# Decode attention on the tensor engine: full-array transposes and spread for maxima and new-key probabilities, regrouped value products

A Trainium2 kernel in raw Bass, reviewed for correctness before it was run.

## The reference

~~~python
import jax, jax.numpy as jnp
from jax import lax
import numpy as np
D_MODEL = 1024
BATCH = 1
SEQ = 1024
DEPTH = 1
DEC_BATCH = 8
DEC_SEQ = 4
PAST_LEN = 4096
PAGE_SIZE = 128
N_HEADS = 8
QK_NOPE = 64
QK_ROPE = 32
V_DIM = 64
Q_LORA = 384
KV_LORA = 256
CONV_DIM = 512
CONV_WIDTH = 31
D_FF = 2816
N_MEM = 256
MEM_HEADS = 4
MEM_HEAD_DIM = D_MODEL // MEM_HEADS
ROPE_BASE = 10000.0
EPS = 1e-6
QUERY_BLOCK = 128
NEG_INF = -1e30
ATTN_SCALE = (QK_NOPE + QK_ROPE) ** -0.5
MEM_SCALE = MEM_HEAD_DIM ** -0.5
D_IN = Q_LORA + KV_LORA + QK_ROPE + 2 * CONV_DIM
D_MIX = N_HEADS * V_DIM + CONV_DIM
kernel_name = 'hymba_mla_conformer_macaron_decoder_step'
def rmsnorm(x, g):
    xf = x.astype(jnp.float32)
    y = xf * lax.rsqrt(jnp.mean(xf * xf, axis=-1, keepdims=True) + EPS)
    return (y * g.astype(jnp.float32)).astype(x.dtype)
def layernorm(x, g, b):
    xf = x.astype(jnp.float32)
    mu = jnp.mean(xf, axis=-1, keepdims=True)
    var = jnp.mean(jnp.square(xf - mu), axis=-1, keepdims=True)
    y = (xf - mu) * lax.rsqrt(var + EPS) * g.astype(jnp.float32) + b.astype(jnp.float32)
    return y.astype(x.dtype)
def rope(x, pos):
    half = QK_ROPE // 2
    inv = ROPE_BASE ** (-jnp.arange(half, dtype=jnp.float32) / half)
    ang = pos.astype(jnp.float32)[:, None] * inv[None, :]
    shp = (pos.shape[0],) + (1,) * (x.ndim - 3) + (half,)
    cos = jnp.cos(ang).reshape(shp)
    sin = jnp.sin(ang).reshape(shp)
    xf = x.astype(jnp.float32)
    x1, x2 = xf[..., :half], xf[..., half:]
    return jnp.concatenate([x1 * cos - x2 * sin, x2 * cos + x1 * sin], axis=-1).astype(x.dtype)
def swiglu_ffn(x, g, w_gate, w_up, w_down):
    h = rmsnorm(x, g)
    return (jax.nn.silu(h @ w_gate) * (h @ w_up)) @ w_down
def mixer_project(x, pos, mix_norm, w_in, q_norm, w_q_up, kv_norm, w_k_up):
    B, T = x.shape[:2]
    z = rmsnorm(x, mix_norm) @ w_in
    cq, ckv, kr, uc = jnp.split(z, [Q_LORA, Q_LORA + KV_LORA, Q_LORA + KV_LORA + QK_ROPE], axis=-1)
    q = (rmsnorm(cq, q_norm) @ w_q_up).reshape(B, T, N_HEADS, QK_NOPE + QK_ROPE)
    q_nope, q_rope = q[..., :QK_NOPE], rope(q[..., QK_NOPE:], pos)
    q_lat = jnp.einsum('bthd,chd->bthc', q_nope, w_k_up)
    c_kv = rmsnorm(ckv, kv_norm)
    k_rope = rope(kr, pos)
    a, gt = jnp.split(uc, 2, axis=-1)
    u = a * jax.nn.sigmoid(gt)
    return q_lat, q_rope, c_kv, k_rope, u
def mla_attend(q_lat, q_rope, q_pos, segs):
    B, Q = q_lat.shape[:2]
    blk = QUERY_BLOCK if Q % QUERY_BLOCK == 0 else Q
    nb = Q // blk
    def to_blocks(a):
        return jnp.moveaxis(a.reshape((B, nb, blk) + a.shape[2:]), 1, 0)
    def one_block(args):
        ql, qr, qp = args
        scores = []
        for c, kr, kp in segs:
            s = (jnp.einsum('bqhc,btc->bhqt', ql, c)
                 + jnp.einsum('bqhr,btr->bhqt', qr, kr)).astype(jnp.float32) * ATTN_SCALE
            scores.append(jnp.where(kp[None, :] <= qp[:, None], s, NEG_INF))
        p = jax.nn.softmax(jnp.concatenate(scores, axis=-1), axis=-1).astype(ql.dtype)
        out = None
        off = 0
        for c, _, kp in segs:
            n = kp.shape[0]
            part = jnp.einsum('bhqt,btc->bqhc', p[..., off:off + n], c)
            out = part if out is None else out + part
            off += n
        return out
    o = lax.map(one_block, (to_blocks(q_lat), to_blocks(q_rope), q_pos.reshape(nb, blk)))
    return jnp.moveaxis(o, 0, 1).reshape(B, Q, N_HEADS, KV_LORA)
def conv_module(u_ext, conv_w, conv_b, ln_g, ln_b):
    y = lax.conv_general_dilated(u_ext, conv_w[:, None, :].astype(u_ext.dtype), window_strides=(1,),
                                 padding='VALID', dimension_numbers=('NWC', 'WIO', 'NWC'),
                                 feature_group_count=CONV_DIM) + conv_b
    return jax.nn.silu(layernorm(y, ln_g, ln_b))
def mix_output(o_lat, u_ext, w_v_up, conv_w, conv_b, ln_g, ln_b, w_out):
    B, T = o_lat.shape[:2]
    mla_o = jnp.einsum('bqhc,chv->bqhv', o_lat, w_v_up).reshape(B, T, N_HEADS * V_DIM)
    conv_o = conv_module(u_ext, conv_w, conv_b, ln_g, ln_b)
    return jnp.concatenate([mla_o, conv_o], axis=-1) @ w_out
def memory_kv(mem, mem_norm, w_mk, w_mv):
    B = mem.shape[0]
    mn = rmsnorm(mem, mem_norm)
    mk = (mn @ w_mk).reshape(B, N_MEM, MEM_HEADS, MEM_HEAD_DIM)
    mv = (mn @ w_mv).reshape(B, N_MEM, MEM_HEADS, MEM_HEAD_DIM)
    return mk, mv
def cross_attend(x, cross_norm, w_cq, mk, mv, w_co):
    B, T = x.shape[:2]
    q = (rmsnorm(x, cross_norm) @ w_cq).reshape(B, T, MEM_HEADS, MEM_HEAD_DIM)
    s = jnp.einsum('bthd,bmhd->bhtm', q, mk.astype(q.dtype)).astype(jnp.float32) * MEM_SCALE
    p = jax.nn.softmax(s, axis=-1).astype(q.dtype)
    o = jnp.einsum('bhtm,bmhd->bthd', p, mv.astype(q.dtype)).reshape(B, T, D_MODEL)
    return o @ w_co
def setup_inputs(seed: int = 0) -> dict:
    key = jax.random.key(seed)
    keys = iter(jax.random.split(key, 48))
    f32 = jnp.float32
    def nrm(shape, scale=1.0):
        return jax.random.normal(next(keys), shape, f32) * scale
    def gain(n):
        return 1.0 + nrm((DEPTH, n), 0.01)
    n_pages = PAST_LEN // PAGE_SIZE
    n_used = DEC_BATCH * n_pages
    n_phys = (n_used * 5) // 4
    perm = jax.random.permutation(next(keys), n_phys)
    page_table = perm[:n_used].reshape(DEC_BATCH, n_pages).astype(jnp.int32)
    inp = {}
    inp['x_prompt'] = nrm((BATCH, SEQ, D_MODEL))
    inp['x_sample'] = nrm((DEC_BATCH, DEC_SEQ, D_MODEL))
    inp['mem_prompt'] = nrm((BATCH, N_MEM, D_MODEL))
    inp['cache_kv_latent'] = nrm((DEPTH, n_phys, PAGE_SIZE, KV_LORA))
    inp['cache_k_rope'] = nrm((DEPTH, n_phys, PAGE_SIZE, QK_ROPE))
    inp['state_conv'] = nrm((DEPTH, DEC_BATCH, CONV_WIDTH - 1, CONV_DIM), 0.5)
    inp['cache_mem_k'] = nrm((DEPTH, DEC_BATCH, N_MEM, MEM_HEADS, MEM_HEAD_DIM))
    inp['cache_mem_v'] = nrm((DEPTH, DEC_BATCH, N_MEM, MEM_HEADS, MEM_HEAD_DIM))
    inp['page_table'] = page_table
    inp['ffn1_norm'] = gain(D_MODEL)
    inp['ffn1_w_gate'] = nrm((DEPTH, D_MODEL, D_FF), D_MODEL ** -0.5)
    inp['ffn1_w_up'] = nrm((DEPTH, D_MODEL, D_FF), D_MODEL ** -0.5)
    inp['ffn1_w_down'] = nrm((DEPTH, D_FF, D_MODEL), D_FF ** -0.5)
    inp['mix_norm'] = gain(D_MODEL)
    inp['w_in'] = nrm((DEPTH, D_MODEL, D_IN), D_MODEL ** -0.5)
    inp['q_norm'] = gain(Q_LORA)
    inp['w_q_up'] = nrm((DEPTH, Q_LORA, N_HEADS * (QK_NOPE + QK_ROPE)), Q_LORA ** -0.5)
    inp['kv_norm'] = gain(KV_LORA)
    inp['w_k_up'] = nrm((DEPTH, KV_LORA, N_HEADS, QK_NOPE), KV_LORA ** -0.5)
    inp['w_v_up'] = nrm((DEPTH, KV_LORA, N_HEADS, V_DIM), KV_LORA ** -0.5)
    inp['conv_w'] = nrm((DEPTH, CONV_WIDTH, CONV_DIM), CONV_WIDTH ** -0.5)
    inp['conv_b'] = nrm((DEPTH, CONV_DIM), 0.01)
    inp['conv_ln_g'] = gain(CONV_DIM)
    inp['conv_ln_b'] = nrm((DEPTH, CONV_DIM), 0.01)
    inp['w_out'] = nrm((DEPTH, D_MIX, D_MODEL), D_MIX ** -0.5)
    inp['cross_norm'] = gain(D_MODEL)
    inp['mem_norm'] = gain(D_MODEL)
    inp['w_cq'] = nrm((DEPTH, D_MODEL, D_MODEL), D_MODEL ** -0.5)
    inp['w_mk'] = nrm((DEPTH, D_MODEL, D_MODEL), D_MODEL ** -0.5)
    inp['w_mv'] = nrm((DEPTH, D_MODEL, D_MODEL), D_MODEL ** -0.5)
    inp['w_co'] = nrm((DEPTH, D_MODEL, D_MODEL), D_MODEL ** -0.5)
    inp['ffn2_norm'] = gain(D_MODEL)
    inp['ffn2_w_gate'] = nrm((DEPTH, D_MODEL, D_FF), D_MODEL ** -0.5)
    inp['ffn2_w_up'] = nrm((DEPTH, D_MODEL, D_FF), D_MODEL ** -0.5)
    inp['ffn2_w_down'] = nrm((DEPTH, D_FF, D_MODEL), D_FF ** -0.5)
    inp['final_norm'] = 1.0 + nrm((D_MODEL,), 0.01)
    return inp
def reference(x_prompt, x_sample, mem_prompt, cache_kv_latent, cache_k_rope, state_conv,
              cache_mem_k, cache_mem_v, page_table,
              ffn1_norm, ffn1_w_gate, ffn1_w_up, ffn1_w_down,
              mix_norm, w_in, q_norm, w_q_up, kv_norm, w_k_up, w_v_up,
              conv_w, conv_b, conv_ln_g, conv_ln_b, w_out,
              cross_norm, mem_norm, w_cq, w_mk, w_mv, w_co,
              ffn2_norm, ffn2_w_gate, ffn2_w_up, ffn2_w_down, final_norm):
    xp, xs = x_prompt, x_sample
    T = xp.shape[1]
    Bd, Td = xs.shape[:2]
    pos_p = jnp.arange(T, dtype=jnp.int32)
    pos_s = PAST_LEN + jnp.arange(Td, dtype=jnp.int32)
    pos_past = jnp.arange(PAST_LEN, dtype=jnp.int32)
    kvl_p, kr_p, cs_p, mk_p, mv_p = [], [], [], [], []
    kvl_s, kr_s, cs_s = [], [], []
    for l in range(DEPTH):
        xp = xp + 0.5 * swiglu_ffn(xp, ffn1_norm[l], ffn1_w_gate[l], ffn1_w_up[l], ffn1_w_down[l])
        xs = xs + 0.5 * swiglu_ffn(xs, ffn1_norm[l], ffn1_w_gate[l], ffn1_w_up[l], ffn1_w_down[l])
        q_lat, q_rope, c_kv, k_rope, u = mixer_project(
            xp, pos_p, mix_norm[l], w_in[l], q_norm[l], w_q_up[l], kv_norm[l], w_k_up[l])
        o_lat = mla_attend(q_lat, q_rope, pos_p, ((c_kv, k_rope, pos_p),))
        u_ext = jnp.pad(u, ((0, 0), (CONV_WIDTH - 1, 0), (0, 0)))
        xp = xp + mix_output(o_lat, u_ext, w_v_up[l], conv_w[l], conv_b[l],
                             conv_ln_g[l], conv_ln_b[l], w_out[l])
        kvl_p.append(c_kv)
        kr_p.append(k_rope)
        cs_p.append(u_ext[:, -(CONV_WIDTH - 1):])
        q_lat, q_rope, c_new, kr_new, u = mixer_project(
            xs, pos_s, mix_norm[l], w_in[l], q_norm[l], w_q_up[l], kv_norm[l], w_k_up[l])
        past_c = cache_kv_latent[l][page_table].reshape(Bd, PAST_LEN, KV_LORA).astype(c_new.dtype)
        past_kr = cache_k_rope[l][page_table].reshape(Bd, PAST_LEN, QK_ROPE).astype(kr_new.dtype)
        o_lat = mla_attend(q_lat, q_rope, pos_s,
                           ((past_c, past_kr, pos_past), (c_new, kr_new, pos_s)))
        u_ext = jnp.concatenate([state_conv[l].astype(u.dtype), u], axis=1)
        xs = xs + mix_output(o_lat, u_ext, w_v_up[l], conv_w[l], conv_b[l],
                             conv_ln_g[l], conv_ln_b[l], w_out[l])
        kvl_s.append(c_new)
        kr_s.append(kr_new)
        cs_s.append(u_ext[:, -(CONV_WIDTH - 1):])
        mk, mv = memory_kv(mem_prompt, mem_norm[l], w_mk[l], w_mv[l])
        xp = xp + cross_attend(xp, cross_norm[l], w_cq[l], mk, mv, w_co[l])
        xs = xs + cross_attend(xs, cross_norm[l], w_cq[l], cache_mem_k[l], cache_mem_v[l], w_co[l])
        mk_p.append(mk)
        mv_p.append(mv)
        xp = xp + 0.5 * swiglu_ffn(xp, ffn2_norm[l], ffn2_w_gate[l], ffn2_w_up[l], ffn2_w_down[l])
        xs = xs + 0.5 * swiglu_ffn(xs, ffn2_norm[l], ffn2_w_gate[l], ffn2_w_up[l], ffn2_w_down[l])
    y_prompt = rmsnorm(xp, final_norm)
    y_sample = rmsnorm(xs, final_norm)
    return (y_prompt, y_sample,
            jnp.stack(kvl_p), jnp.stack(kr_p), jnp.stack(cs_p), jnp.stack(mk_p), jnp.stack(mv_p),
            jnp.stack(kvl_s), jnp.stack(kr_s), jnp.stack(cs_s))
_drawn_inputs = setup_inputs
def setup_inputs(seed=0):
    import zlib
    import numpy as np
    out = dict(_drawn_inputs(seed))
    spreads = {}
    factors = {'cache_kv_latent': 3.28,
     'cache_k_rope': 6.067,
     'ffn1_norm': 8.0,
     'mix_norm': 5.098,
     'q_norm': 8.0,
     'kv_norm': 16.64,
     'conv_b': 26.522,
     'conv_ln_g': 64.0,
     'conv_ln_b': 64.0,
     'cross_norm': 26.112,
     'mem_norm': 17.115,
     'ffn2_norm': 46.841,
     'final_norm': 34.561}
    for name, (base, spread) in spreads.items():
        noise = np.random.default_rng([zlib.crc32(name.encode()), seed]).standard_normal(out[name].shape)
        drawn = base * np.exp(spread * noise) if base else spread * noise
        out[name] = __import__('jax').numpy.asarray(drawn.astype(out[name].dtype))
    for name, factor in factors.items():
        out[name] = (out[name] * factor).astype(out[name].dtype)
    return out
~~~

## The kernel before

This version passed the check below.

Parts that the change does not touch are left out, as marked.

~~~python
from contextlib import ExitStack
import numpy as np
import concourse.bass as bass
from concourse import mybir
F32 = mybir.dt.float32
F32R = mybir.dt.float32r
I32 = mybir.dt.int32
ALU = mybir.AluOpType
ACT = mybir.ActivationFunctionType
AX_X = mybir.AxisListType.X
P = 128
D_MODEL = 1024
SEQ = 1024
DEC_BATCH = 8
DEC_SEQ = 4
PAST_LEN = 4096
PAGE = 128
N_HEADS = 8
QK_NOPE = 64
QK_ROPE = 32
QK = QK_NOPE + QK_ROPE
V_DIM = 64
Q_LORA = 384
KV_LORA = 256
CONV_DIM = 512
CONV_WIDTH = 31
D_FF = 2816
N_MEM = 256
MEM_HEADS = 4
MEM_HEAD_DIM = D_MODEL // MEM_HEADS
ROPE_BASE = 10000.0
EPS = 1e-6
NEG_INF = -1e30
ATTN_SCALE = QK ** -0.5
MEM_SCALE = MEM_HEAD_DIM ** -0.5
NS = DEC_BATCH * DEC_SEQ
T = SEQ + NS
NTT = 3
TT = T // NTT
KC = D_MODEL // P
QT = SEQ // P
PAST = CONV_WIDTH - 1
FF_CHUNKS = D_FF // P
FF_GROUPS = (6, 5)
FF_ROUNDS = FF_CHUNKS // sum(FF_GROUPS)
N_PAGES = PAST_LEN // PAGE
ROW_KEYS = 16
ROWS = PAGE // ROW_KEYS
HALF_PAGES = P // ROWS
HALVES = N_PAGES // HALF_PAGES
UNITS = DEC_BATCH * HALVES
SLOTS = 5
US = PAST + SEQ + DEC_BATCH * (PAST + DEC_SEQ)
U_S0 = PAST + SEQ
U_FFN = 2 * FF_CHUNKS + KC * FF_ROUNDS * len(FF_GROUPS)
U_WIN = U_FFN
U_KV = U_WIN + 14
U_OUT = U_KV + 2
U_CQ = U_OUT + KC
U_CO = U_CQ + KC
U_FFN2 = U_CO + KC
U_ALL = U_FFN2 + U_FFN
G_FFN1, G_MIX, G_CROSS, G_MEM, G_FFN2, G_FINAL = (8 * i for i in range(6))
G_Q = 48
G_KV = 51
G_CONVB = 53
G_LNG = 57
G_LNB = 61
N_G = 65
C_IDENT = 0
C_ONES = 128
C_CMASK = 256
C_ROT = 384
C_SEL = C_ROT + P
C_SMASK = C_SEL + P
C_RMASK = C_SMASK + DEC_BATCH * NS
C_FOLD = C_RMASK + DEC_BATCH
C_ROW = C_FOLD + P
C_COS = -(-(C_ROW + 1) // 8) * 8
C_SIN = C_COS + T
N_C = C_SIN + T
# ... lines 82 to 108 left out
class Steps:
    def __init__(self, eng, sem):
        self.eng, self.sem, self.base, self.n, self.stack = eng, sem, 0, 0, []
    def mark(self, ins):
        ins.then_inc(self.sem, 1)
        self.n += 1
# ... lines 115 to 123 left out
def hybrid_layer(nc, a, o):
    ctx = ExitStack()
    with ctx:
# ... lines 127 to 168 left out
        GMAX = max(FF_GROUPS)
# ... lines 170 to 194 left out
        XS = x_off + 4 * 9 * (KV_LORA + QK_ROPE) + 8704 + 4 * T
# ... lines 196 to 224 left out
        SLOT = 4 * ROW_KEYS * KV_LORA
        kr_off = rest + SLOT
        c_off = [rest] + [kr_off + 8 * ROW_KEYS * QK_ROPE + n * SLOT for n in range(SLOTS - 1)]
        c_nat = [at("c_nat%d" % n, [P, ROW_KEYS, KV_LORA], off) for n, off in enumerate(c_off)]
        kr_nat = at("kr_nat", [P, 2, ROW_KEYS * QK_ROPE], kr_off)
        wk_raw = at("wk_raw", [P, 2, 1024], hi_off)[:, :, 512:1024]
        wk_t = at("wk_t", [QK_NOPE, N_HEADS, KV_LORA], c_off[4])
        wv_raw = at("wv_raw", [P, 2, N_HEADS * V_DIM], c_off[1])
        ql_off = c_off[SLOTS - 1] + SLOT
        q_lat = at("q_lat", [P, 2, DEC_BATCH, N_HEADS, DEC_SEQ], ql_off)
        o_lat = at("o_lat", [P, 2, N_HEADS, NS], ql_off + 5184)
        o_b = at("o_b", [P, KV_LORA], ql_off + 4160)
        s_new = at("s_new", [NS, DEC_BATCH, NS], ql_off + 2048)
        nm_row = at("nm_row", [1, 4, NS], ql_off + 3072)
        m_row = at("m_row", [1, NS], ql_off + 3584)
        p_new = at("p_new", [P, NS], ql_off + 3712)
        d_mx = at("d_mx", [P, DEC_BATCH, 3], ql_off + 3840)
        d_sum = at("d_sum", [P, DEC_BATCH, 3], ql_off + 3936)
        d_stat = at("d_stat", [P, 4, DEC_BATCH], ql_off + 4032)
        conv_s = at("conv_s", [P, DEC_BATCH, CONV_WIDTH], ql_off + 7232)
        assert ql_off + 8224 <= uy_off, (ql_off + 8224, uy_off)
        c_t = at("c_t", [P, 2, 4, 512], raw_off)
        kr_t = at("kr_t", [P, 512], raw_off + 16384)
        p_tr = at("p_tr", [P, 2, 512], raw_off + 18432)
        p_soft = at("p_soft", [P, T], const_off + 4 * C_COS)
        q_rp = at("q_rp", [P, DEC_BATCH, 4, N_HEADS, DEC_SEQ], const_off + 4 * C_SIN)
# ... lines 251 to 275 left out
        RING = 7
# ... lines 277 to 279 left out
        ps = ctx.enter_context(nc.psum_tensor("ps", [P, 8, 512], F32))
        sems = {}
        def sem(name):
            if name not in sems:
                sems[name] = ctx.enter_context(nc.semaphore(name))
# ... lines 285 to 310 left out
        CS_DMAS = 2 + DEC_BATCH
# ... lines 312 to 321 left out
        x_keep = nc.dram_tensor("x_keep", (P, KC * T), F32, kind="Internal").ap()
# ... lines 323 to 338 left out
        X_HALVES = 2 * QT
# ... lines 340 to 346 left out
        SETS = [(t, range(h0, h0 + n)) for t in range(QT) for n in [4 if t < 2 else 2 if t < 4 else 1]
                for h0 in range(0, N_HEADS, n)]
        SET_HEADS = [sum(len(hs) for _, hs in SETS[:i]) for i in range(len(SETS) + 1)]
        SET_TURNS = [-(-(t + 1) * len(hs) // 4) for t, hs in SETS]
        TURNS_BEFORE = [sum(SET_TURNS[:i]) for i in range(len(SETS) + 1)]
        AT_TOTAL = 2 * QT
        STEP_OF_LAST = {}
# ... lines 354 to 365 left out
        QG = [(True, r, tt) for r in range(2) for tt in range(NTT)] + [(False, i, tt) for tt in range(NTT) for i in range(4)]
        Q_EV = [sum(1 if rope else 2 for rope, _, _ in QG[:i]) for i in range(len(QG) + 1)]
        ROPE_DMAS = 2 * N_HEADS
        Q_BANK = [i % 6 for i in range(12)] + [1, 3, 4, 5, 1, 3]
        Q_BEFORE = [max([j for j in range(i) if Q_BANK[j] == Q_BANK[i]], default=None) for i in range(len(QG))]
        FIRST_SCORES = {14: 0, 16: 1}
        FIRST_EXPS = {15: 0, 17: 1}
        FIRST_HEADS = [i for i, (rope, _, tt) in enumerate(QG) if not rope and tt == 0][-1] + 1
# ... lines 374 to 403 left out
        CONV_OPS = CONV_WIDTH + DEC_SEQ
        CONV_SAMPLE_OPS = {8 * (t + 1): t for t in range(DEC_SEQ)}
        CONV_TOTAL = 4 * CONV_OPS
        TURNS = 9
        TURN_OF = [(0, 0), (0, 1), (0, 2), (0, 3), None, (1, 0), (1, 1), (1, 2), (1, 3)]
# ... lines 409 to 416 left out
        X_STEPS = 2 * QT
# ... lines 418 to 429 left out
        class Norm:
            s_sq, s_ms, s_rt, s_rs, s_xn, s_hi, s_lo = (
                sem("norm_" + s) for s in ("squares", "sums", "roots", "recips", "scaled", "hi", "lo"))
            def __init__(self, n, width, g0, tiles, nt, src, hi, lo, by_plane, second):
                self.second = second
                self.n, self.width, self.g0, self.tiles, self.nt = n, width, g0, tiles, nt
# ... lines 436 to 449 left out
            def squares(self, act, tt):
                c0, w = self.tiles[tt]
                for k in range(self.n):
                    i = self.of + tt * self.n + k
                    sq = tt * self.n + k
                    if sq >= 3 or self.second:
                        act.wait_ge(self.s_ms, max(i - 2, self.of))
                    act.activation(self.nt["sq"][:, sq % 3, 0:w], self.src(k, c0, w), ACT.Square).then_inc(self.s_sq, 1)
            def root(self, act, tt):
                act.wait_ge(self.s_ms, self.of + (tt + 1) * self.n)
                if tt >= 2 or self.second:
                    act.wait_ge(self.s_rs, self.ot + max(tt - 1, 0))
                w = self.tiles[tt][1]
                act.activation(self.nt["rt"][:, tt % 2, 0:w], ps[:, 6 + tt % 2, 0:w], ACT.Sqrt,
                               bias=epsc[:, 0:1], scale=1.0 / self.width).then_inc(self.s_rt, 1)
            def highs(self, act):
                for tt, k in self.split_order:
                    c0, w = self.tiles[tt]
                    act.wait_ge(self.s_xn, self.of + tt * self.n + k + 1)
                    act.activation(self.hi(k, c0, w), self.src(k, c0, w), ACT.Copy).then_inc(self.s_hi, 1)
            def sum(self, pe, tt):
                w = self.tiles[tt][1]
# ... lines 472 to 490 left out
            def recip(self, dve, tt):
                w = self.tiles[tt][1]
                if tt >= 2 or self.second:
                    dve.wait_ge(self.s_xn, self.of + max(tt - 1, 0) * self.n)
                dve.wait_ge(self.s_rt, self.ot + tt + 1)
                dve.reciprocal(self.nt["rs"][:, tt % 2, 0:w], self.nt["rt"][:, tt % 2, 0:w]).then_inc(self.s_rs, 1)
            def scaled(self, dve, tt):
                c0, w = self.tiles[tt]
                dve.wait_ge(self.s_rs, self.ot + tt + 1)
                for k in range(self.n):
                    y = self.src(k, c0, w)
                    dve.scalar_tensor_tensor(out=y, in0=y, scalar=gains[:, self.g0 + k:self.g0 + k + 1],
                                             in1=self.nt["rs"][:, tt % 2, 0:w], op0=ALU.mult, op1=ALU.mult).then_inc(self.s_xn, 1)
        TILES = [(t * TT, TT) for t in range(NTT)]
        class LateNorm:
# ... lines 506 to 544 left out
            def sum(self, pe, tt):
                pe.wait_ge(self.s_acc, self.of + NTT * (KC - 1) + tt + 1)
                if tt >= 2:
                    pe.wait_ge(self.s_rt, self.ot + tt - 1)
                pe.matmul(ps[:, 6 + tt % 2, 0:TT], ones, self.nt["acc"][:, tt, :], start=True, stop=True).then_inc(self.s_ms, KC)
            def sums_after(self, pe, unit):
                for tt in ((0, 1), (2,))[unit]:
# ... lines 552 to 558 left out
            def recip(self, dve, tt):
                dve.wait_ge(self.s_rt, self.ot + tt + 1)
                dve.reciprocal(self.rs[:, tt, :], self.nt["rt"][:, tt % 2, :]).then_inc(self.s_rs, 1)
            def high(self, act, tt, k):
                act.activation(self.hi(k, tt * TT, TT), x_res[:, k, tt * TT:(tt + 1) * TT], ACT.Copy,
                               scale=gains[:, self.g0 + k:self.g0 + k + 1]).then_inc(self.s_hi, 1)
            def low(self, dve, tt, k):
                dve.wait_ge(self.s_hi, self.oh + (NTT * k + tt + 1 if self.early else KC * tt + k + 1))
                dve.scalar_tensor_tensor(
                    out=self.lo(k, tt * TT, TT), in0=x_res[:, k, tt * TT:(tt + 1) * TT],
                    scalar=gains[:, self.g0 + k:self.g0 + k + 1], in1=self.hi(k, tt * TT, TT).bitcast(F32),
                    op0=ALU.mult, op1=ALU.subtract).then_inc(self.s_lo, 1)
            def roots(self, act):
                for tt in range(NTT):
# ... lines 573 to 586 left out
        class FirstNorm(LateNorm):
# ... lines 588 to 596 left out
            def spread_recip(self, dve):
                dve.wait_ge(self.s_rt, NTT)
                dve.reciprocal(x_stats[:, 2, 0:QT + 1], x_stats[:, 1, 0:QT + 1]).then_inc(self.s_acc, KC * NTT)
            def spread(self, pe, tt):
                pe.wait_ge(self.s_acc, KC * NTT)
# ... lines 602 to 619 left out
        FF_SIZES = [(sum(FF_GROUPS[:i]), n) for i, n in enumerate(FF_GROUPS)]
        FF_SPAN = sum(FF_GROUPS)
        DN_ROUND = len(FF_GROUPS) * KC
        U_ROUND = 2 * FF_SPAN + DN_ROUND
        LAST_BLOCKS = [(6, 0), (6, 1), (7, 0), (7, 1), (6, 2), (7, 2)]
        assert [mb for mb, tt in LAST_BLOCKS if tt == 0] == [KC - 2, KC - 1]
        EARLY_TOK = (NTT - 1) * TT // P
        class FFN:
            gate_done, up_done, down_done, gate_scaled, silu_done, mul_done, ghi_done, g_ready, x_ready = (
                sem("ffn_" + s) for s in ("gate", "up", "down", "gate_scaled", "silu", "mul", "ghi", "glo", "xres"))
            CHUNKS = NTT * FF_CHUNKS
            DOWNS = NTT * DN_ROUND * FF_ROUNDS
# ... lines 632 to 640 left out
            def loads(self, sp, first):
                def unit(n, slot, dst, src, free):
                    if not free:
                        sp.wait_ge(w_split, n - 1)
                    sp.dma_start(dst, src).then_inc(w_landed[slot], 16)
                wgr = self.wg.rearrange("(k p) f -> p k f", p=P)
                wur = self.wu.rearrange("(k p) f -> p k f", p=P)
                wdr = self.wd.rearrange("(c p) m -> p c m", p=P)
                gate_dst = [w_raw[:, s, :].rearrange("p (k f) -> p k f", k=KC) for s in range(2)]
                for gi, (c0, n) in enumerate(FF_SIZES * FF_ROUNDS):
# ... lines 651 to 658 left out
                    with sp.Fori(0, KC // 2) as m:
                        for s in range(2):
                            unit(ub + 2 * m + s, s, w_raw[:, s, 0:n * P].rearrange("p (c f) -> p c f", c=n),
                                 wdr[:, c0:c0 + n, bass.ds((2 * m + s) * P, P)], False)
            def pe(self, pe, opening=None, closing=None):
                for r in range(FF_ROUNDS):
                    for gi, (c0, n) in enumerate(FF_SIZES):
# ... lines 666 to 841 left out
        class OutProjection:
            mm_done, taken = sem("linear_mm"), sem("linear_taken")
            BLOCKS = 2 * KC
# ... lines 845 to 918 left out
        TOK = [(t * P, P) for t in range(QT)] + [(SEQ, NS)]
        LAST_TOK = [((tt + 1) * TT - 1) // P for tt in range(NTT)]
        X_TURNS = [0, 1, 2, 3, 4, 5, 8, 6, 7]
        X_BANKS = {0: (6, 7), 1: (2, 5), 2: (1, 4), 3: (6, 7), 4: (2, 5), 5: (1, 4), 8: (6, 7), 6: (2, 5), 7: (6, 7)}
        X_AFTER = {3: 0, 4: 1, 5: 2, 8: 3, 6: 4, 7: 8}
        X_OF_WINDOW = [(0, 1, 2), (3, 4, 5), (8, 6, 7)]
        X_LOADS = [((0,), x_parts[0]), ((1,), x_parts[1]), ((2,), x_parts[2]), ((3, 4), x_parts[3]), ((5,), x_parts[4]), ((8,), x_landed[1]),
# ... lines 926 to 928 left out
        Y_BANKS = [(0, 1), (3, 4), (2, 7)]
        Y_SUMS = [1, 2 * EARLY_TOK + 2]
# ... lines 931 to 934 left out
        def _(sp):
            sp.dma_start(ident, a["const"][:, C_IDENT:C_IDENT + P]).then_inc(const_in, 16)
            sp.dma_start(vrows[G_FFN1:G_FFN1 + 8, :], a["ffn1_norm"].rearrange("a (k p) -> (a k) p", p=P)).then_inc(const_in, 16)
            for n, (tiles, landed) in enumerate(X_LOADS):
# ... lines 939 to 1030 left out
            def ring_load(g):
                b, c = g // 4, g % 4
                src = a["cache_mem_k" if c < 2 else "cache_mem_v"][0, b].rearrange("(t p) h d -> t p (h d)", p=P)[c % 2]
                sp.dma_start(ring[g % RING][:, :], src).then_inc(ring_in[g % RING][0], 16)
            sp.wait_ge(w_split, U_CO)
            for g in range(5):
# ... lines 1037 to 1060 left out
        def _(pool):
# ... lines 1062 to 1085 left out
            for k in range(3):
# ... lines 1087 to 1091 left out
                for src, hi, _ in parts:
                    pool.tensor_copy(hi, src).then_inc(wq_split, 1)
                for n, (src, hi, lo) in enumerate(parts):
                    pool.wait_ge(wq_split, 4 * k + n + 1)
                    pool.tensor_tensor(lo, src, hi.bitcast(F32), ALU.subtract).then_inc(wq_split, 1)
            pool.wait_ge(rows_done, 1)
            for h in range(UNITS):
# ... lines 1099 to 1109 left out
                if h >= 2:
                    pool.wait_ge(turned_pe, TURNS * (h - 2) + 5)
                pool.indirect_dma_start(kr_nat[:, h % 2, :], None, kr_rows, index).then_inc(kr_in[h % 2], 16)
            pool.wait_ge(pv_done, UNITS)
            with pool.Fori(U_OUT // 2, U_CO // 2) as m:
# ... lines 1115 to 1122 left out
        def _(pe):
# ... lines 1124 to 1133 left out
            def first_row_turned():
                pe.transpose(ps[:, 0, 0:8], vrows[0:8, :], ident[0:8, 0:8]).then_inc(xt_done, 1)
            def rows_turned():
                pe.wait_ge(gains_in_d, 16 * 11)
# ... lines 1138 to 1343 left out
            def values(sets):
# ... lines 1345 to 1350 left out
                for n in range(0, len(heads), 2):
                    p = heads[n][2] % 4 // 2
                    for kb in range(t + 1):
                        pe.wait_ge(pt_ev, max(TURNS_BEFORE[i] + (b0 + kb) // 4 + 1 for i, b0, _ in heads[n:n + 2]))
                        for e, (i, b0, h) in enumerate(heads[n:n + 2]):
                            mm = pe.matmul(ps[e * V_DIM:(e + 1) * V_DIM, bank, p * P:(p + 1) * P], v_all[:, kb, h, :],
# ... lines 1357 to 1396 left out
            def d_scores(h):
                b, d = h // 2, h % 2
                if b:
                    pe.wait_ge(dexp_done, 3 * (b - 1) + d + 1)
                    pe.wait_ge(mx_done, h - 1)
                for part, turns in enumerate(((0, 1, 2, 3), (4,), (5, 6, 7, 8))):
                    for i in turns:
                        pe.wait_ge(*key_turn_taken(h, i))
                    for j in range(4):
                        out = ps[32 * j:32 * j + NS, 4 + d, :]
                        if part == 1:
                            mm = pe.matmul(out, qr_rows[:, b, j, :], kr_t[:, :], start=False, stop=False)
                        else:
                            mm = pe.matmul(out, q_rows[:, part // 2, b, :], c_t[:, part // 2, j, :], start=(part == 0),
                                           stop=(part == 2))
                mm.then_inc(sc_mm, 1)
            def d_maxima_turned(b):
                pe.wait_ge(mx_done, 2 * b + 2)
                if b:
                    pe.wait_ge(dpt_dve, b)
                pe.transpose(ps[0:1, 6, 0:P], d_stat[:, 0, b:b + 1], ident).then_inc(mx_mm, 1)
            def d_maxima_spread(b):
                pe.wait_ge(nmr_done, 4 * (b + 1))
                pe.matmul(ps[:, 6, P:P + 1], nm_row[:, :, :].rearrange("p j q -> p (j q)"), ones[0:1, 0:1], start=True,
                          stop=True).then_inc(mx_mm, 1)
            def d_probs(b, d):
                if d:
                    pe.wait_ge(dpt_act, b + 1)
                else:
                    pe.wait_ge(dsums, 3 * b + 3)
                for n in range(4):
                    mm = pe.transpose(ps[:, 6, n * P:(n + 1) * P], p_soft[:, d * 512 + n * P:d * 512 + (n + 1) * P], ident)
                mm.then_inc(dpt_mm, 1)
            def d_probs_new(b):
                pe.wait_ge(dexp_done, 3 * b + 3)
                pe.wait_ge(dsums, 3 * b + 1)
                pe.transpose(ps[0:NS, 6, 0:NS], p_soft[0:NS, 1024:1024 + NS], ident[0:NS, 0:NS])
                pe.matmul(ps[:, 6, 64:65], fold, d_stat[:, 2, b:b + 1], start=True, stop=True).then_inc(dpt_mm, 1)
            def d_values(b, d):
                if d:
                    pe.wait_ge(dpt_dve, b + 1)
                elif b:
                    pe.wait_ge(ol_done, 2 * b)
                values = c_nat[slot(2 * b + d)[0]]
                for n in range(4):
                    for j in range(4):
                        mm = pe.matmul(ps[32 * j:32 * j + NS, 7, 0:KV_LORA], p_tr[:, d, n * P + 32 * j:n * P + 32 * j + NS],
                                       values[:, 4 * n + j, :], start=(d == 0 and n == 0),
                                       stop=(d == 1 and n == 3 and j > 0))
                if d:
# ... lines 1447 to 1456 left out
            def d_after(h, i):
                if h % 2 == 0 and 2 <= h <= UNITS and i == 2:
                    d_maxima_turned(h // 2 - 1)
                if h % 2 == 0 and 2 <= h <= UNITS and i == 4:
                    d_maxima_spread(h // 2 - 1)
                if h % 2 == 0 and h >= 4 and i == 1:
                    d_folded(h // 2 - 2)
                if h % 2 == 1 and 3 <= h <= UNITS + 1:
                    b = (h - 3) // 2
                    if i == 0:
                        d_probs_new(b)
                    if i in (2, 5):
                        d_probs(b, (i - 2) // 3)
                    if i in (6, 8):
                        d_values(b, (i - 6) // 2)
            for i in range(3, TURNS):
                keys_turned(0, i)
            pe.wait_ge(wkt_act, 2)
            pe.matmul(ps[:, 5, 0:N_HEADS * NS], sel4, q_all[QK_NOPE:QK, :, SEQ:T],
                      start=True, stop=True).then_inc(ql_mm, 1)
            pe.wait_ge(wkt_act, 4)
            for h in range(N_HEADS):
                for k in range(2):
                    mm = pe.matmul(ps[:, 4, k * 256 + h * NS:k * 256 + (h + 1) * NS], wk_t[:, h, k * P:(k + 1) * P],
                                   q_all[0:QK_NOPE, h, SEQ:T], start=True, stop=True)
            mm.then_inc(ql_mm, 1)
            pe.wait_ge(ql_done, 7)
# ... lines 1484 to 1522 left out
                if h % 2 == 1 and 7 <= h <= 13 and i == 1:
                    mem_back((h - 7) // 2)
                at = (0, 2, 4, 7) if h % 2 == 0 else (1, 3, 4, 7)
                if i in at and (h >= UNITS or h >= 6 and h % 2 == 0):
                    p, piece = (h - 6) // 2 if h <= UNITS else h - UNITS + 5, at.index(i)
                    mem_product(2 * p + piece // 2, piece % 2)
            for h in range(1, UNITS + 3):
                for i in range(TURNS):
                    if h < UNITS:
                        keys_turned(h, i)
                    d_after(h, i)
                    mem_after(h, i)
                if h < UNITS:
                    d_scores(h)
            def ln_means(tt):
                c0, w = TILES[tt]
                for k in range(4):
                    mm = pe.matmul(ps[:, 4 + tt, 0:w], ones, uy[:, k, c0:c0 + w], start=(k == 0), stop=(k == 3))
                mm.then_inc(lm_mm, 1)
            def ln_variances(tt):
                c0, w = TILES[tt]
                if tt == 0:
                    pe.wait_ge(vup_done, 1)
                if tt == 1:
                    pe.wait_ge(lmu, 3)
# ... lines 1548 to 1685 left out
            for c in range(2):
                pe.transpose(ps[:, 6 + c, 0:P], co_s[:, c * P:(c + 1) * P], ident).then_inc(coh_pe, 1)
            for mb in range(KC):
                w_co.first_block(pe, mb, heads_ready)
# ... lines 1690 to 1719 left out
        def _(act):
# ... lines 1721 to 1835 left out
                               ACT.Copy).then_inc(wkt_act, 1)
            def keys_taken(h, i):
                act.wait_ge(turned_pe, TURNS * h + i + 1)
                act.activation(keys_home(h, i), ps[:, (TURNS * h + i) % 3, :], ACT.Copy).then_inc(turned_act, 1)
            def d_exp(b, d):
                if d == 0:
                    act.wait_ge(nmb_done, b + 1)
                    if b:
                        act.wait_ge(dpt_mm, 3 * b)
                if d < 2:
                    rows, out, src = P, p_soft[:, d * 512:(d + 1) * 512], ps[:, 4 + d, :]
                else:
                    rows, out, src = NS, p_soft[0:NS, 1024:1024 + NS], s_new[:, b, :]
                act.activation(out, src, ACT.Exp, bias=d_stat[0:rows, 1, b:b + 1], scale=1.0,
                               accum_out=d_sum[0:rows, b, d:d + 1]).then_inc(dexp_done, 1)
            def d_probs(b):
                act.wait_ge(dpt_mm, 3 * b + 2)
                if b:
                    act.wait_ge(pv_done, 2 * b - 1)
                act.activation(p_tr[:, 0, :], ps[:, 6, :], ACT.Copy).then_inc(dpt_act, 1)
            def mem_taken(p):
                act.wait_ge(mkv_mm, 2 * p + 2)
                if p < 4:
                    act.activation(mk_x[:, 2 * p:2 * p + 2, :], ps[:, 3, :].rearrange("p (u n) -> p u n", u=2),
                                   ACT.Copy).then_inc(mkv_ev, 1)
# ... lines 1861 to 1897 left out
            def heads_high(i):
# ... lines 1899 to 1901 left out
                else:
                    act.wait_ge(mixh_pe, 2)
                    src = ps[:, 2, :].rearrange("p (k n) -> p k n", k=4)[:, :, 0:w]
                act.activation(h_hi[:, 0:4, c0:c0 + w], src, ACT.Copy).then_inc(mixh_act, 1)
            def ln_mean(tt):
                c0, w = TILES[tt]
# ... lines 1908 to 2030 left out
        def _(dve):
# ... lines 2032 to 2060 left out
            def z_scaled(m, s, tt):
                dve.wait_ge(z_mm, 2 * NTT * m + NTT * s + tt + 1)
                dve.tensor_tensor(z[:, bass.ds(2 * m + s, 1), tt * TT:(tt + 1) * TT], ps[:, NTT * s + tt:NTT * s + tt + 1, 0:TT],
                                  rs[:, tt:tt + 1, :], ALU.mult).then_inc(z_dve, 1)
            for s in range(2):
                for tt in range(NTT):
# ... lines 2067 to 2082 left out
            def conv_values(j):
                for tt in range(NTT):
                    dve.wait_ge(z_mm, 6 * NTT + 2 * NTT * j + tt + 1)
                    for u, cut in conv_input(j, tt):
                        dve.tensor_tensor(u, cut(ps), cut(rs), ALU.mult).then_inc(z_dve, 1)
            def conv_gates(j):
                for tt in range(NTT):
                    dve.wait_ge(z_mm, 6 * NTT + 2 * NTT * j + NTT + tt + 1)
                    dve.wait_ge(u_mul, 4 * j + (1, 2, 4)[tt])
                    dve.tensor_tensor(sig_t[:, tt, :], ps[:, NTT + tt, 0:TT], rs[:, tt, :], ALU.mult).then_inc(gate_rs, 1)
                dve.wait_ge(z_dve, 8 * NTT + 4 * (j + 1))
                for tt in range(NTT):
                    dve.wait_ge(u_sig, NTT * j + tt + NTT + 1)
                    for u, cut in conv_input(j, tt):
                        dve.tensor_tensor(u, u, cut(sig_t), ALU.mult).then_inc(u_mul, 1)
            conv_values(0)
            dve.wait_ge(x_moved, 16)
# ... lines 2100 to 2151 left out
            CONV_TURNS = 3 * [1] + 3 * [3] + 10 * [5] + [3, 2, 2]
            def sample_conv(j, t):
# ... lines 2154 to 2159 left out
                steps.wait()
                dve.tensor_scalar(y, y, gains[:, G_CONVB + j:G_CONVB + j + 1], None, ALU.add).then_inc(cvs, 1)
            def conv_steps(n):
                for step in range(conv_at[0], min(conv_at[0] + n, CONV_TOTAL)):
# ... lines 2164 to 2171 left out
                    if w == 0:
                        dve.tensor_scalar(y, x, conv_w[:, j, 0:1], gains[:, G_CONVB + j:G_CONVB + j + 1],
                                          ALU.mult, ALU.add).then_inc(cvs, 1)
                    else:
                        dve.scalar_tensor_tensor(out=y, in0=x, scalar=conv_w[:, j, w:w + 1], in1=y, op0=ALU.mult,
# ... lines 2177 to 2186 left out
            for i in range(2 * NTT):
# ... lines 2188 to 2190 left out
                if i >= 2:
                    dve.wait_ge(rope_done, i - 1)
                dve.tensor_tensor(qr_rot[:, i % 2, :], ps[:, 6 + i % 2, 0:TT], sin4[:, cols], ALU.mult).then_inc(rp_a, 1)
                x = qr_raw[:, r, cols]
                steps.mark(dve.tensor_tensor(x, x, cos4[:, cols], ALU.mult))
# ... lines 2196 to 2199 left out
            def maxima(i):
# ... lines 2201 to 2205 left out
                steps.wait()
                dve.tensor_reduce(neg_max(i), set_scores(i), AX_X, ALU.max, negate=True).then_inc(nm_done, 1)
            def sums_turned_over(half):
                dve.wait_ge(exp_done, half_ends[half])
                dve.reciprocal(row_recips(half), small[:, 32 + 4 * (half % 2):36 + 4 * (half % 2)]).then_inc(row_sums, 1)
            def scaled(half):
                t, k0 = half // 2, half % 2 * 2
# ... lines 2213 to 2215 left out
                steps.wait()
                dve.tensor_tensor(o, o, out[:, 1], ALU.mult).then_inc(at_o, 1)
            half_ends = [4 * (half + 1) for half in range(AT_TOTAL)]
            maxima(0)
# ... lines 2220 to 2224 left out
                if ends:
                    sums_turned_over(half_of(i - 1)[0])
                if 1 <= i < len(SETS) - 1:
                    maxima(i + 1)
                if i + 1 < len(SETS) and i % 2 == 0:
                    conv_steps(2 if i % 8 == 0 else 1)
                if ends:
                    dve.wait_ge(pv_mm, i)
                    scaled(half_of(i - 1)[0])
            dve.wait_ge(at_o, AT_TOTAL)
            steps.mark(dve.memset(q_rp[:, :, :, :, :], 0.0))
            steps.mark(dve.memset(p_new[:, :], 0.0))
            steps.mark(dve.memset(d_mx[:, :, :], NEG_INF))
            steps.mark(dve.memset(d_sum[:, :, :], 0.0))
            steps.wait()
            dve.nop().then_inc(ql_done, 1)
            def d_maxima(h):
                b, d = h // 2, h % 2
                dve.wait_ge(sc_mm, h + 1)
                mx = dve.tensor_reduce(d_mx[:, b, d:d + 1], ps[:, 4 + d, :], AX_X, ALU.max)
                if d == 0:
                    mx.then_inc(mx_done, 1)
                    return
                steps.mark(mx)
                steps.wait()
                dve.wait_ge(mx_done, 2 * b + 1)
                dve.tensor_reduce(d_stat[:, 0, b:b + 1], d_mx[:, b, :], AX_X, ALU.max).then_inc(mx_done, 1)
            def d_row_maxima(b):
                dve.wait_ge(mx_mm, 2 * b + 1)
                steps.mark(dve.tensor_reduce(m_row[:, :], ps[0:1, 6, 0:P].rearrange("p (j q) -> p q j", j=4), AX_X, ALU.max))
                steps.wait()
                for j in range(4):
                    dve.tensor_scalar(nm_row[:, j, :], m_row[:, :], -1.0, None, ALU.mult).then_inc(nmr_done, 1)
            def d_biases(b):
                dve.wait_ge(mx_mm, 2 * b + 2)
                dve.tensor_copy(d_stat[:, 1, b:b + 1], ps[:, 6, P:P + 1]).then_inc(nmb_done, 1)
            def d_sums(b):
                dve.wait_ge(dexp_done, 3 * b + 3)
                dve.tensor_reduce(d_stat[:, 2, b:b + 1], d_sum[:, b, :], AX_X, ALU.add).then_inc(dsums, 1)
            def d_probs(b):
                dve.wait_ge(dpt_mm, 3 * b + 3)
                if b:
                    dve.wait_ge(pv_done, 2 * b)
                dve.tensor_copy(p_tr[:, 1, :], ps[:, 6, :]).then_inc(dpt_dve, 1)
            def d_recips(b):
                dve.wait_ge(dpt_mm, 3 * b + 1)
                if b:
                    dve.wait_ge(pv_done, 2 * b)
                dve.tensor_copy(p_new[0:NS, :], ps[0:NS, 6, 0:NS]).then_inc(dsums, 1)
                dve.reciprocal(d_stat[:, 3, b:b + 1], ps[:, 6, 64:65]).then_inc(dsums, 1)
            def d_scaled(b):
                dve.wait_ge(pv_done, 2 * b + 2)
                dve.wait_ge(dsums, 3 * b + 3)
                if b:
                    dve.wait_ge(ot_mm, b)
                dve.tensor_scalar(o_b[:, :], ps[:, 7, 0:KV_LORA], d_stat[:, 3, b:b + 1], None, ALU.mult).then_inc(ob_done, 1)
            def d_kept(b):
                dve.wait_ge(ot_mm, b + 1)
                for k in range(2):
                    dve.tensor_copy(o_lat4[:, k, :, b, :],
                                    ps[:, 7, 352 + k * NS:352 + (k + 1) * NS].rearrange("p (h t) -> p h t", h=N_HEADS))\
                       .then_inc(ol_done, 1)
            def mem_taken(i):
                dve.wait_ge(memt_pe, i + 1)
                q, cols = 4 * (i % 2), slice((i // 2) * P, (i // 2 + 1) * P)
                dve.tensor_tensor(mem_t[:, q:q + 4, cols], ps[:, 3, :].rearrange("p (k n) -> p k n", k=4),
                                  gains[:, G_MEM + q:G_MEM + q + 4].unsqueeze(2).to_broadcast([P, 4, P]), ALU.mult).then_inc(memt_dve, 1)
            for h in range(UNITS + 3):
                even, odd = h % 2 == 0, h % 2 == 1
# ... lines 2294 to 2317 left out
                if h == 3:
                    dve.wait_ge(mem_normed, 3)
                    dve.reciprocal(small[:, 4:6], small[:, 2:4]).then_inc(mem_normed, 1)
                    dve.wait_ge(mem_normed, 4)
                    for t in range(2):
                        dve.tensor_scalar(mem_in[:, t, :], mem_in[:, t, :], small[:, 4 + t:5 + t], None,
                                          ALU.mult).then_inc(mem_normed, 1)
                if h == 0:
                    dve.wait_ge(ql_mm, 1)
# ... lines 2327 to 2348 left out
            def ln_scaled(tt):
                c0, w = TILES[tt]
                dve.wait_ge(lrt, tt + 1)
                dve.reciprocal(ln_rt[:, tt, 0:w], ln_rt[:, tt, 0:w]).then_inc(lsc, 1)
                dve.wait_ge(lsc, 5 * tt + 1)
                for k in range(4):
                    x = uy[:, k, c0:c0 + w]
                    dve.tensor_tensor(x, x, ln_rt[:, tt, 0:w], ALU.mult).then_inc(lsc, 1)
            def ln_low(tt):
                c0, w = TILES[tt]
# ... lines 2359 to 2390 left out
            def query_taken(n, tt):
                dve.wait_ge(xq_mm, NTT * n + tt + 1)
                dve.scalar_tensor_tensor(out=xq(n)[:, tt * TT:(tt + 1) * TT], in0=ps[:, NTT * (n % 2) + tt, 0:TT], scalar=MEM_SCALE,
                                         in1=cross_n.rs[:, tt, :], op0=ALU.mult, op1=ALU.mult).then_inc(xq_dve, 1)
            for n in range(KC):
                for tt in range(NTT):
# ... lines 2397 to 2404 left out
            def x_normed(j):
# ... lines 2406 to 2408 left out
                p = xp[:, j % 2, :].rearrange("p (g n) -> p g n", g=2)
                dve.tensor_tensor(p, p, x_stat(2, j).unsqueeze(2).to_broadcast([P, 2, N_MEM]), ALU.mult).then_inc(xnorm, 1)
            def x_low(j):
                t = j // 2
# ... lines 2413 to 2420 left out
            def c_maxima(b):
                dve.wait_ge(csc_mm, b + 1)
                dve.tensor_reduce(small[:, 40:41], ps[:, 6, 0:N_MEM], AX_X, ALU.max, negate=True).then_inc(cnm, 1)
            def c_normed(b):
                dve.wait_ge(cexp, b + 1)
                steps.mark(dve.reciprocal(small[:, 42:43], small[:, 41:42]))
                steps.wait()
                dve.tensor_scalar(cs[:, :], cs[:, :], small[:, 42:43], const[:, C_RMASK + b:C_RMASK + b + 1], ALU.mult,
                                  ALU.mult).then_inc(cpn, 1)
            x_maxima(0)
            c_turned(0, 0)
# ... lines 2432 to 2463 left out
            def y_recip_of(part):
                dve.wait_ge(*past(y_root, 2 * part + 1))
                a, b = (0, EARLY_TOK) if part == 0 else (EARLY_TOK, QT + 1)
                dve.reciprocal(small[:, 16 + a:16 + b], small[:, a:b]).then_inc(y_root[0], 1)
            def y_half(i):
                c0, w = TOK[i]
                dve.wait_ge(*past(y_root, 2 if i < EARLY_TOK else 4))
                dve.wait_ge(*y_half_turned(i, 1))
                dve.tensor_scalar(y_out[0:w, i, 512:1024], ps[0:w, Y_BANKS[i % 3][1], :], small[0:w, 16 + i:17 + i], None, ALU.mult).then_inc(y_dve[0], 1)
            def closing(n_last):
                if n_last == 4:
# ... lines 2475 to 2484 left out
_INS = ["x_prompt", "x_sample", "mem_prompt", "cache_kv_latent", "cache_k_rope", "state_conv", "cache_mem_k",
# ... lines 2486 to 2489 left out
_OUTS = [(1, SEQ, D_MODEL), (DEC_BATCH, DEC_SEQ, D_MODEL), (1, 1, SEQ, KV_LORA), (1, 1, SEQ, QK_ROPE),
         (1, 1, PAST, CONV_DIM), (1, 1, N_MEM, MEM_HEADS, MEM_HEAD_DIM), (1, 1, N_MEM, MEM_HEADS, MEM_HEAD_DIM),
         (1, DEC_BATCH, DEC_SEQ, KV_LORA), (1, DEC_BATCH, DEC_SEQ, QK_ROPE), (1, DEC_BATCH, PAST, CONV_DIM)]
def kernel(**inputs):
# ... lines 2494 to 2497 left out
    for name in _INS:
        x = np.ascontiguousarray(inputs[name])
        arrays[f"in_{name}"] = x
        a[name] = nc.dram_tensor(f"in_{name}", x.shape, mybir.dt.from_np(x.dtype), kind="ExternalInput").ap()
    arrays["in_const"] = constant_table()
    a["const"] = nc.dram_tensor("in_const", (P, N_C), F32, kind="ExternalInput").ap()
    outs = [nc.dram_tensor(f"out_{i}", s, F32, kind="ExternalOutput").ap() for i, s in enumerate(_OUTS)]
# ... lines 2505 to 2508 left out
~~~

## The change

The small tensor-engine steps of decode attention (turning the row maxima, spreading the negated maxima, turning the new-key probabilities) used one-column, one-row or 32-wide operands. This version pads them with zeros in three buffers, the new `mx_pad` and `pn_src` and a wider `nm_row`, so that each uses all 128 rows and more than 64 columns of the array. The two value products of a batch row move from turns 6 and 8 to the end of the turn loop. There they sit beside `d_scores`, which also works in 32-column strips.

~~~diff
--- before.py
+++ after.py
@@ -234,9 +234,13 @@
         q_lat = at("q_lat", [P, 2, DEC_BATCH, N_HEADS, DEC_SEQ], ql_off)
         o_lat = at("o_lat", [P, 2, N_HEADS, NS], ql_off + 5184)
         o_b = at("o_b", [P, KV_LORA], ql_off + 4160)
         s_new = at("s_new", [NS, DEC_BATCH, NS], ql_off + 2048)
-        nm_row = at("nm_row", [1, 4, NS], ql_off + 3072)
+        aux_off = raw_off + 22528
+        mx_pad = at("mx_pad", [P, 80], aux_off)
+        nm_row = at("nm_row", [P, 4, NS], aux_off + 320)
+        pn_src = at("pn_src", [P, 72], aux_off + 832)
+        assert aux_off + 832 + 288 <= const_off
         m_row = at("m_row", [1, NS], ql_off + 3584)
         p_new = at("p_new", [P, NS], ql_off + 3712)
         d_mx = at("d_mx", [P, DEC_BATCH, 3], ql_off + 3840)
         d_sum = at("d_sum", [P, DEC_BATCH, 3], ql_off + 3936)
@@ -1413,12 +1417,12 @@
             def d_maxima_turned(b):
                 pe.wait_ge(mx_done, 2 * b + 2)
                 if b:
                     pe.wait_ge(dpt_dve, b)
-                pe.transpose(ps[0:1, 6, 0:P], d_stat[:, 0, b:b + 1], ident).then_inc(mx_mm, 1)
+                pe.transpose(ps[0:72, 6, 0:P], mx_pad[:, b:b + 72], ident).then_inc(mx_mm, 1)
             def d_maxima_spread(b):
                 pe.wait_ge(nmr_done, 4 * (b + 1))
-                pe.matmul(ps[:, 6, P:P + 1], nm_row[:, :, :].rearrange("p j q -> p (j q)"), ones[0:1, 0:1], start=True,
+                pe.matmul(ps[:, 6, P:P + 1], nm_row[:, :, :].rearrange("p j q -> p (j q)"), ones[:, 0:1], start=True,
                           stop=True).then_inc(mx_mm, 1)
             def d_probs(b, d):
                 if d:
                     pe.wait_ge(dpt_act, b + 1)
@@ -1429,10 +1433,10 @@
                 mm.then_inc(dpt_mm, 1)
             def d_probs_new(b):
                 pe.wait_ge(dexp_done, 3 * b + 3)
                 pe.wait_ge(dsums, 3 * b + 1)
-                pe.transpose(ps[0:NS, 6, 0:NS], p_soft[0:NS, 1024:1024 + NS], ident[0:NS, 0:NS])
-                pe.matmul(ps[:, 6, 64:65], fold, d_stat[:, 2, b:b + 1], start=True, stop=True).then_inc(dpt_mm, 1)
+                pe.transpose(ps[0:72, 6, 0:P], pn_src[:, :], ident)
+                pe.matmul(ps[:, 6, 192:193], fold, d_stat[:, 2, b:b + 1], start=True, stop=True).then_inc(dpt_mm, 1)
             def d_values(b, d):
                 if d:
                     pe.wait_ge(dpt_dve, b + 1)
                 elif b:
@@ -1466,10 +1470,8 @@
                     if i == 0:
                         d_probs_new(b)
                     if i in (2, 5):
                         d_probs(b, (i - 2) // 3)
-                    if i in (6, 8):
-                        d_values(b, (i - 6) // 2)
             for i in range(3, TURNS):
                 keys_turned(0, i)
             pe.wait_ge(wkt_act, 2)
             pe.matmul(ps[:, 5, 0:N_HEADS * NS], sel4, q_all[QK_NOPE:QK, :, SEQ:T],
@@ -1531,8 +1533,11 @@
                     if h < UNITS:
                         keys_turned(h, i)
                     d_after(h, i)
                     mem_after(h, i)
+                if h % 2 == 1 and 3 <= h <= UNITS + 1:
+                    d_values((h - 3) // 2, 0)
+                    d_values((h - 3) // 2, 1)
                 if h < UNITS:
                     d_scores(h)
             def ln_means(tt):
                 c0, w = TILES[tt]
@@ -1844,9 +1849,9 @@
                         act.wait_ge(dpt_mm, 3 * b)
                 if d < 2:
                     rows, out, src = P, p_soft[:, d * 512:(d + 1) * 512], ps[:, 4 + d, :]
                 else:
-                    rows, out, src = NS, p_soft[0:NS, 1024:1024 + NS], s_new[:, b, :]
+                    rows, out, src = NS, pn_src[0:NS, 0:NS], s_new[:, b, :]
                 act.activation(out, src, ACT.Exp, bias=d_stat[0:rows, 1, b:b + 1], scale=1.0,
                                accum_out=d_sum[0:rows, b, d:d + 1]).then_inc(dexp_done, 1)
             def d_probs(b):
                 act.wait_ge(dpt_mm, 3 * b + 2)
@@ -2233,8 +2238,11 @@
                     scaled(half_of(i - 1)[0])
             dve.wait_ge(at_o, AT_TOTAL)
             steps.mark(dve.memset(q_rp[:, :, :, :, :], 0.0))
             steps.mark(dve.memset(p_new[:, :], 0.0))
+            steps.mark(dve.memset(mx_pad[:, :], 0.0))
+            steps.mark(dve.memset(nm_row[:, :, :], 0.0))
+            steps.mark(dve.memset(pn_src[:, :], 0.0))
             steps.mark(dve.memset(d_mx[:, :, :], NEG_INF))
             steps.mark(dve.memset(d_sum[:, :, :], 0.0))
             steps.wait()
             dve.nop().then_inc(ql_done, 1)
@@ -2247,15 +2255,15 @@
                     return
                 steps.mark(mx)
                 steps.wait()
                 dve.wait_ge(mx_done, 2 * b + 1)
-                dve.tensor_reduce(d_stat[:, 0, b:b + 1], d_mx[:, b, :], AX_X, ALU.max).then_inc(mx_done, 1)
+                dve.tensor_reduce(mx_pad[:, b:b + 1], d_mx[:, b, :], AX_X, ALU.max).then_inc(mx_done, 1)
             def d_row_maxima(b):
                 dve.wait_ge(mx_mm, 2 * b + 1)
                 steps.mark(dve.tensor_reduce(m_row[:, :], ps[0:1, 6, 0:P].rearrange("p (j q) -> p q j", j=4), AX_X, ALU.max))
                 steps.wait()
                 for j in range(4):
-                    dve.tensor_scalar(nm_row[:, j, :], m_row[:, :], -1.0, None, ALU.mult).then_inc(nmr_done, 1)
+                    dve.tensor_scalar(nm_row[0:1, j, :], m_row[:, :], -1.0, None, ALU.mult).then_inc(nmr_done, 1)
             def d_biases(b):
                 dve.wait_ge(mx_mm, 2 * b + 2)
                 dve.tensor_copy(d_stat[:, 1, b:b + 1], ps[:, 6, P:P + 1]).then_inc(nmb_done, 1)
             def d_sums(b):
@@ -2270,9 +2278,9 @@
                 dve.wait_ge(dpt_mm, 3 * b + 1)
                 if b:
                     dve.wait_ge(pv_done, 2 * b)
                 dve.tensor_copy(p_new[0:NS, :], ps[0:NS, 6, 0:NS]).then_inc(dsums, 1)
-                dve.reciprocal(d_stat[:, 3, b:b + 1], ps[:, 6, 64:65]).then_inc(dsums, 1)
+                dve.reciprocal(d_stat[:, 3, b:b + 1], ps[:, 6, 192:193]).then_inc(dsums, 1)
             def d_scaled(b):
                 dve.wait_ge(pv_done, 2 * b + 2)
                 dve.wait_ge(dsums, 3 * b + 3)
                 if b:
~~~

## The check

The check is the build for the chip, then a run in the instruction-level simulator with its race detector on. The run must end, and the outputs must be finite and agree with the reference within bounds. The ways it can end:

A. it passes
B. a data race: two accesses to the same memory (SBUF, PSUM or DRAM) that nothing orders, a PSUM bank conflict among them
C. a semaphore race: a wait that different increments can meet, or an increment or clear that is not ordered with a wait and can change what the wait sees
D. deadlock or hang: instructions wait on each other for ever, whether the build finds the cycle, the simulator stops, or the run times out
E. NaN or inf turns up in an output or on the way
F. wrong values: finite, but they differ from the reference by more than the check allows
G. a read of memory that was never written or still holds another tile's data, or an access out of bounds
H. the build refuses the kernel: no space, an operand or instruction that the hardware rules do not allow, or a check of the builder such as low-precision accumulation
I. the chip stops the program with an error

## The review, before the run

**Placement.** `p_tr` is 4096 bytes at `raw_off + 18432`, so it ends at `raw_off + 22528`, exactly `aux_off`. `mx_pad` takes 320 bytes, `nm_row` 512 and `pn_src` 288, so the offsets 0, 320 and 832 do not overlap. An assert keeps the end, `raw_off + 23648`, below `const_off`. The tail is probably the last part of the low-half weight buffers, but the layout lines are not shown. This is the place that deserves the least trust.

- Start of life: the memsets follow `dve.wait_ge(at_o, AT_TOTAL)`, when the prompt's projections and value products are finished.
- End of life: Pool starts the next weight split after `pv_done >= UNITS`. Every PE read of the three buffers precedes the last `d_values`. This is the same bound `p_tr` already relies on.

**Initialisation.** All three buffers are cleared over their full extent and marked before `steps.wait()`. `mx_done`, `nmr_done` and `nmb_done` are all raised later on the same engine, so PE and ACT see the zeros.

**`mx_pad`.** The slice `b:b+72` reaches column 79 of 80 at b=7. Row 0 of the result is column b, the only row `d_row_maxima` reads. The slice also reads columns b+1 onward, which DVE writes later. Column b+1 is written in `d_maxima(2b+3)` after `sc_mm >= 2b+4`. PE issues the transpose at h=2b+2, turn 2, before `d_scores(2b+2)` and `d_scores(2b+3)`. The write is therefore ordered after the read.

**`nm_row`.** Only partition 0 is rewritten, and the other 127 stay zero, so summing against `ones[:, 0:1]` returns the same value. The rewrite for b+1 waits for `mx_mm >= 2b+3`, which is after PE's spread for b.

**`pn_src`.** ACT writes the 32×32 corner. `d_exp(b, 0)` waits for `dpt_mm >= 3b`, so the previous transpose is done before the buffer is overwritten. The padded transpose yields the same `ps[0:NS, 6, 0:NS]`. Its wider output covers columns 0–127, which would hit the fold's old column 64. Both the matmul and the reciprocal now use column 192.

**Bank 6.**
- The maxima transpose waits for `dpt_dve >= b`. The previous ACT copy is already covered by `dpt_act` inside `d_probs(b-1, 1)`.
- The spread waits for all four `nmr_done` increments per b.
- `d_probs_new` waits for the third exponential, which implies the bias read is finished.
- `d_probs(b, 0)` waits for `dsums >= 3b+3`.
- Writing three quadrants instead of one meets no reader still in flight. No accumulation group is open in this bank.

**Moved value products.** UNITS is 16; h=3,5,…,17 still gives b=0..7 and 16 increments of `pv_done`.
- Increment 2b+2 stays after `keys_turned(h, 8)`, so DVE's `d_scaled` sees nearly the same position.
- Increment 2b+1 moves later. The visible ACT waiter needs it only for the next b, in `d_probs`.
- With five slots, unit h+2 reloads unit h−3's slot and is not turned until two trips later, so the load cannot close a cycle.
- Both halves of `p_tr` are ready: `d_probs(b, 1)` waited for `dpt_act`, and `d_values(b, 1)` waits for `dpt_dve`.
- Bank 7 is guarded by `ol_done >= 2b`.
- The hidden part of `mem_after` could hold a wait at turn 8, but the shown turns stop at 7.

**Shapes and numerics.** Stationary [128,72] with a 128×128 identity gives [72,128], which is legal. All operands are fp32 in 4-byte-aligned slices. Padding adds only zeros, and `-1e30` is finite.

A: 83%, B: 6%, C: 1%, D: 3%, E: 1%, F: 3%, G: 1%, H: 2%, I: 0%.
Forecast: A.

## The result

The version passed the check. It also gave the right result on a Trainium2 chip.

## Which parts matter

Each of these was run through the same check:

- the change without its part at lines 1417 to 1434 (from `pe.transpose(ps[0:1, 6, 0:P], d_stat[:, 0, b:b + 1], ident).then_inc(m`) of the kernel before: was refused by the build ("AssertionError: matmul contraction dimension (K) mismatch: lhsT has 128, rhs has 1 /   line 1126, in hybrid_layer: @block.tensor /   line 1535, in _: d_after(h, i)")
- the change without its part at lines 2237 to 2251 (from `steps.mark(dve.memset(d_mx[:, :, :], NEG_INF))`) of the kernel before: read memory that it had not written, or went out of bounds ("RuntimeError: Attempt to read data for sbuf tensor nm_row_124 (id: 81) accessed memory that's potentially conflicting with /   - w_lo_52 (line 134, ")
- the change without its part at lines 2257 to 2274 (from `dve.tensor_scalar(nm_row[:, j, :], m_row[:, :], -1.0, None, ALU.mult).`) of the kernel before: was refused by the build ("AssertionError: tensor_scalar partition size mismatch: AP[0] has 128 partitions, AP[1] has 1 partitions /   line 2513, in kernel: hybrid_layer(nc, a, outs) /   line 2035, in hybrid_layer: @block.vector")

## Why

Two kinds of claim matter: the padding must add nothing to a result, and every wider access must be ordered against all that it now touches.

**The spread of the negated maxima.** This padding carries a number. `nm_row` is now 128 partitions, contracted against `ones[:, 0:1]`, so partitions 1–127 are summed into every bias. DVE writes only `nm_row[0:1, j, :]`; the rest is zero because of `dve.memset(nm_row[:, :, :], 0.0)`. The part at lines 2237 to 2251 holds the three memsets and the write of the maxima into `mx_pad`; of these, only its memset touches `nm_row`. With that part left out, the simulator refused the read of `nm_row`, naming `w_lo_52` as the conflicting tile. So these bytes overlay a weight buffer and the zeros are needed. The other two runs show that the shape change must be made on both engines. The old PE lines give a contraction mismatch of 128 against 1, and the old DVE lines give a partition mismatch of 128 against 1.

**The other two pads.** In the transpose of `mx_pad[:, b:b + 72]`, extra columns become extra output rows, and `d_row_maxima` reads row 0 only. In `pn_src`, partitions 32–127 meet zeros of the identity in output columns 0–31, so finite padding adds nothing. The left-out run named only `nm_row`; it does not show what missing zeros in the other two would do to the outputs.

**Column b+1 of `mx_pad`.** The transpose for b also reads it. It is written in `d_maxima(2b+3)`, after `dve.wait_ge(sc_mm, h + 1)`, that is 2b+4. PE issues that `d_scores` at the end of trip 2b+3, and the transpose in trip 2b+2, turn 2.

**Reuse of `pn_src`.** PE reads it in `d_probs_new(b-1)`, whose increment brings `dpt_mm` to 3b−2. ACT's next round opens with `act.wait_ge(dpt_mm, 3 * b)`.

**Bank 6.** The wider transposes touch partitions 0–71 instead of one row or 32. For b>0, `d_maxima_turned` waits for `dpt_dve >= b`, the last copy of the previous row. `d_probs_new` waits for `dexp_done >= 3b+3`, which lies behind the bias copy through `nmb_done`. `d_probs(b, 0)` waits for `dsums >= 3b+3`, after both DVE reads.

**The fold's column.** Writer and reader moved together to `192:193`. Had only the matmul moved, the reciprocal at column 64 would have read `pn_src[64, 0:72]` on partitions 0–71. Those are zeros, giving inf (not run). The fold starts a group in the bank after the transpose; the Trainium skill's "PSUM — Partial Sum Buffer" says that such a start clears status bits and leaves data, so columns 0–31 survive.

**The moved value products.** Trips 3, 5, …, 17 give b = 0..7, two calls each, as before. Both calls still precede `d_scores(h)`, so their order against the scores is unchanged. The first now also follows turns 7 and 8; the second already followed the key turns of both. A cycle would need an engine to hold those turns back until `pv_done` reaches 2b+1 or more. The visible waits ask for 2b−1 (ACT) and 2b (DVE) inside row b, 2b+2 in `d_scaled`, and `UNITS` on Pool after its gather loop.

**Not settled by reading.** Call order on ACT and DVE, the gathers' waits and the writers of the weight buffers are partly in lines left out. There the passing run is the evidence. Whether the padding saves time is not shown.

## On a chip

The version also gave the right result on a Trainium2 chip, so correctness was confirmed beyond the simulator for that run. What stays open is speed: no timing is shown for the padded transposes or the regrouped products. This rests on the reported result; nothing shown measures time.

## The review in hindsight

The forecast was right. The deciding steps were those that turned the wider reads into counts: the `mx_pad` column b+1 argument (`sc_mm >= 2b+4`), the `dpt_mm >= 3b` guard on `pn_src`, and the bank 6 list. The guess that the tail belongs to "the low-half weight buffers" was borne out, for the bytes of `nm_row`, by `w_lo_52` in the left-out run.

One sentence is true but needs a limit: the wider output "covers columns 0–127, which would hit the fold's old column 64". It does overlap, but the transpose is issued first and the fold then overwrites column 64 on all 128 partitions. `d_recips` reads only columns 0–31 and the fold's own column. By the code, leaving both at 64 would still have given the right numbers (not run); the danger lay in moving only one of them.

The review's closing "Padding adds only zeros" covers all three buffers alike, but its own paragraphs keep the cases apart: in `nm_row` the other 127 partitions are summed into the result, while in `mx_pad` only row 0 of the result is read.

## What to carry to other kernels

When a matmul operand is padded to fill the array, ask of each pad whether it lies on the contraction side, where it is summed into the result, or on the output side, where it only fills extra rows. Pads of a matmul operand that are summed into the result and laid over an older buffer must be cleared over their full extent: here the simulator refused the read of `nm_row` in the run that left out its memset. Change the shapes on every engine that shares the buffer, as the two build refusals show, and recheck the wider PSUM output against each reader and writer of that bank.
